# A change to a kernel

A Trainium2 kernel in raw Bass. Each change is traced through the code before it is run; then its result is given, and at the end why.

## The inputs

From the reference program:

~~~python
D_MODEL = 1024
BATCH = 1
SEQ = 512
DEPTH = 1
DEC_BATCH = 8
DEC_SEQ = 1
PAST_LEN = 4096
PAGE_SIZE = 128
RET_HEADS = 4
RET_QK_DIM = D_MODEL // 16
RET_V_DIM = D_MODEL // 8
RET_WIDTH = RET_HEADS * RET_V_DIM
CHUNK = 128
ROPE_BASE = 10000.0
POOL_WINDOWS = (2, 4, 8, 16)
POOL_GROUPS = len(POOL_WINDOWS)
POOL_WIDTH = D_MODEL - RET_WIDTH
POOL_GROUP_DIM = POOL_WIDTH // POOL_GROUPS
POOL_BUF = max(POOL_WINDOWS) - 1
Q_W = RET_HEADS * RET_QK_DIM
K_W = RET_HEADS * RET_QK_DIM
V_W = RET_WIDTH
G_W = RET_WIDTH
IN_WIDTH = Q_W + K_W + V_W + G_W + POOL_WIDTH
SPLITS = [Q_W, Q_W + K_W, Q_W + K_W + V_W, Q_W + K_W + V_W + G_W]
MIX_WIDTH = RET_WIDTH + POOL_WIDTH
N_EXPERTS = 64
TOP_K = 8
N_EXPERT_GROUPS = 8
TOP_GROUPS = 4
EXPERT_DIM = D_MODEL // 4
SHARED_DIM = EXPERT_DIM
ROUTE_SCALE = 2.5
MOE_BLOCK = 1024
EPS = 1e-6
kernel_name = 'hybrid_retention_pool_moe_step'
_drawn_inputs = setup_inputs
def setup_inputs(seed: int = 0) -> dict:
    key = jax.random.key(seed)
    ks = jax.random.split(key, 28)
    f32 = jnp.float32
    def nrm(k, shape, scale):
        return jax.random.normal(k, shape, f32) * scale
    return {
        'x_prompt': nrm(ks[0], (BATCH, SEQ, D_MODEL), 1.0),
        'x_sample': nrm(ks[1], (DEC_BATCH, DEC_SEQ, D_MODEL), 1.0),
        'c_prompt': nrm(ks[2], (BATCH, D_MODEL), 1.0),
        'c_sample': nrm(ks[3], (DEC_BATCH, D_MODEL), 1.0),
        'state_ret': nrm(ks[4], (DEPTH, DEC_BATCH, RET_HEADS, RET_QK_DIM, RET_V_DIM), 1.0),
        'state_pool': nrm(ks[5], (DEPTH, DEC_BATCH, POOL_BUF, POOL_WIDTH), 1.0),
        'norm1': 1.0 + nrm(ks[6], (DEPTH, D_MODEL), 0.02),
        'norm2': 1.0 + nrm(ks[7], (DEPTH, D_MODEL), 0.02),
        'norm_f': 1.0 + nrm(ks[8], (D_MODEL,), 0.02),
        'w_ada': nrm(ks[9], (DEPTH, D_MODEL, 6 * D_MODEL), 0.02),
        'b_ada': nrm(ks[10], (DEPTH, 6 * D_MODEL), 0.02),
        'w_in': nrm(ks[11], (DEPTH, D_MODEL, IN_WIDTH), D_MODEL ** -0.5),
        'w_out': nrm(ks[12], (DEPTH, MIX_WIDTH, D_MODEL), MIX_WIDTH ** -0.5),
        'w_pool': nrm(ks[13], (DEPTH, POOL_GROUPS, POOL_GROUP_DIM, POOL_GROUP_DIM), POOL_GROUP_DIM ** -0.5),
        'pool_scale': 1.0 + nrm(ks[14], (DEPTH, POOL_WIDTH), 0.1),
        'w_router': nrm(ks[15], (DEPTH, D_MODEL, N_EXPERTS), D_MODEL ** -0.5),
        'router_bias': nrm(ks[16], (DEPTH, N_EXPERTS), 0.01),
        'w_exp_gate': nrm(ks[17], (DEPTH, N_EXPERTS, D_MODEL, EXPERT_DIM), D_MODEL ** -0.5),
        'w_exp_up': nrm(ks[18], (DEPTH, N_EXPERTS, D_MODEL, EXPERT_DIM), D_MODEL ** -0.5),
        'w_exp_down': nrm(ks[19], (DEPTH, N_EXPERTS, EXPERT_DIM, D_MODEL), EXPERT_DIM ** -0.5),
        'w_sh_gate': nrm(ks[20], (DEPTH, D_MODEL, SHARED_DIM), D_MODEL ** -0.5),
        'w_sh_up': nrm(ks[21], (DEPTH, D_MODEL, SHARED_DIM), D_MODEL ** -0.5),
        'w_sh_down': nrm(ks[22], (DEPTH, SHARED_DIM, D_MODEL), SHARED_DIM ** -0.5),
    }
def setup_inputs(seed=0):
    import zlib
    import numpy as np
    out = dict(_drawn_inputs(seed))
    spreads = {}
    factors = {}
    for name, (base, spread) in spreads.items():
        noise = np.random.default_rng([zlib.crc32(name.encode()), seed]).standard_normal(out[name].shape)
        drawn = base * np.exp(spread * noise) if base else spread * noise
        out[name] = __import__('jax').numpy.asarray(drawn.astype(out[name].dtype))
    for name, factor in factors.items():
        out[name] = (out[name] * factor).astype(out[name].dtype)
    return out
~~~

## The kernel

This version passes the check below. Parts that the changes do not touch are left out, as marked.

~~~python
from contextlib import ExitStack
import numpy as np
import concourse.bass as bass
from concourse import mybir
F32 = mybir.dt.float32
BF16 = mybir.dt.bfloat16
I32 = mybir.dt.int32
ALU = mybir.AluOpType
ACT = mybir.ActivationFunctionType
AX_X = mybir.AxisListType.X
ds = bass.ds
P = 128
D = 1024
KD = D // P
SEQ = 512
NS = 8
NTOK = SEQ + NS
NT = 5
ROWS = [P, P, P, P, NS]
# ... lines 20 to 25 left out
PAD = 16
NE = 64
EF = 256
EPS = 1e-6
NCH = 12
ADA_ORDER = [2, 3, 0, 1, 8, 9, 4, 5, 6, 7, 10, 11]
FAR = 2048
ARENA = 53200
MAX_OVER = 66
NITEM = 4 + MAX_OVER + 10
NO_SLOT = 640
# ... lines 37 to 39 left out
LOOP_RANK = 51
def plan():
    ones = list(range(55, 64))
# ... lines 43 to 69 left out
FIRST_SLOTS = [0, 1, 3, 2, 4]
# ... lines 71 to 85 left out
SLOT, LOADS = ring()
# ... lines 87 to 99 left out
    out, at = [], 0
# ... lines 101 to 109 left out
C_SIZES = dict(ident=P, psel=P, rope=NT * 2 * 2 * QK, dmat=H * P, qdec=2 * P, kdec=H, gam=4, icnt=4 * 16,
               tri=P, ones=P, iota=NO_SLOT + P, tok=NT * 3, before=64, rowok=NT,
# ... lines 112 to 117 left out
C_W = _at
# ... lines 119 to 163 left out
    put("iota", np.tile(np.arange(NO_SLOT + P), (P, 1)))
# ... lines 165 to 169 left out
    put("before", np.tile((np.arange(8)[None, :] < np.arange(8)[:, None]).reshape(1, 64), (P, 1)))
# ... lines 171 to 174 left out
    put("islot", np.tile(np.arange(NITEM - 4), (P, 1)))
    second = np.stack([np.zeros(P)] + [p >= U * a for a in (1, 2, 3)], 1)
    put("offs", FAR + NTOK * second)
    put("bm", np.tile(np.arange(8), (P, 1)))
    put("bmul", np.tile(64.0 * np.arange(8), (P, 1)))
# ... lines 180 to 182 left out
    put("capr", np.tile(U * np.array(CAP), (P, 1)))
    return c
class Chain:
    def __init__(self, eng, sem, start=0):
        self.eng, self.sem, self.start, self.n = eng, sem, start, 0
    def do(self, ins):
        ins.then_inc(self.sem, 1)
        self.n += 1
    def settle(self):
        self.eng.wait_ge(self.sem, self.start + self.n)
    def link(self, ins):
        self.do(ins)
        self.settle()
def build(nc, I, O):
    ctx = ExitStack()
    with ctx:
        def sem(name):
            return ctx.enter_context(nc.semaphore(name))
        arena = ctx.enter_context(nc.sbuf_tensor("arena", [P, ARENA], F32))
        top = [0]
        def view(at, shape, dt=F32, rows=P):
            n = int(np.prod(shape))
            v = arena[0:rows, at:at + (n // 2 if dt == BF16 else n)]
            if dt != F32:
                v = v.bitcast(dt)
            if len(shape) == 2:
                v = v.rearrange("p (a b) -> p a b", b=shape[1])
            elif len(shape) == 3:
                v = v.rearrange("p (a b c) -> p a b c", b=shape[1], c=shape[2])
            elif len(shape) == 4:
                v = v.rearrange("p (a b c d) -> p a b c d", b=shape[1], c=shape[2], d=shape[3])
            return v
        def place(n):
            at = top[0]
# ... lines 217 to 219 left out
        CST = place(C_W)
# ... lines 221 to 224 left out
        bcA, bcB, bcG = (view(a, (D,)) for a in (bcA_at, bcB_at, bcG_at))
        hT_at = place(KD * NTOK)
        hT = view(hT_at, (KD, NTOK))
        hb_at = place(2 * D)
        hb = view(hb_at, (2, D))
        M = place(4 * NTOK + 4 * (PAD + NTOK) + 4 * NTOK + 8 * NTOK)
        W = place(18432)
        SM = place(64)
        csT_at = place(9 * KD)
        def const(name, n=None, rows=P):
            n = C_SIZES[name] if n is None else n
            at = CST + C_AT[name]
            if name in LATE:
                at = LATE_AT + C_AT[name] - C_W
            return arena[0:rows, at:at + n]
        LATE_AT = CST + C_AT["dmat"]
        ident = const("ident")
        rope = const("rope").rearrange("p (t c q d) -> p t c q d", t=NT, c=2, q=2)
        dmat = const("dmat").rearrange("p (h i) -> p h i", h=H)
        qdec = const("qdec").rearrange("p (a i) -> p a i", a=2)
        gam = const("gam").rearrange("p (s a) -> p s a", s=2)
# ... lines 246 to 252 stand in the diff
        pT = view(M + 4 * NTOK + 4 * (PAD + NTOK), (4, NTOK))
        catT = view(M + 8 * NTOK + 4 * (PAD + NTOK), (8, NTOK))
        xg = view(M, (2, D))
        xgT = [view(M + 2048 + i * 1024, (KD, P)) for i in range(2)]
        sel = [view(M + 4096 + i * 640, (NT, P), BF16) for i in range(2)]
        act_sg = view(M + 5376, (2, EF))
        act_t = view(M + 5888, (2, EF))
        act_a = view(M + 6400, (2, EF))
        aT = view(M + 6912, (2, 2, P))
        Y = view(M + 7424, (2, D))
# ... lines 263 to 295 left out
        def tiny(shape, dt=F32, rows=P):
            at = small[0]
# ... lines 298 to 304 left out
        rstd = tiny((8,))
        bst = tiny((H, 6))
# ... lines 307 to 314 stand in the diff
        top_a = view(small_route + 704, (40, 4))
        top_b = view(small_route + 864, (40, 4))
        top_c = view(small_route + 1024, (40, 2))
# ... lines 318 to 326 left out
        msk = view(small_route + 2424, (NT, NE), BF16)
        gsum = view(small_route + 2744, (8,))
        gates = rep
        gate_rest = biased
        over = view(small_route + 704, (8, NITEM - 4), rows=NE)
        ov_w = view(small_route + 1424, (2, NITEM - 4), rows=NE)
# ... lines 333 to 335 left out
        perm = view(scr + 128, (NE,), rows=NE)
        permcap = view(scr + 192, (NE,), rows=NE)
        cnt = view(scr + 256, (8,), rows=NE)
        present = view(scr + 264, (8,), rows=NE)
        place_o = view(scr + 272, (8,), rows=NE)
        thr = view(scr + 280, (8,), rows=NE)
# ... lines 342 to 345 left out
        erank = view(rt_at + 800, (NE,), I32, rows=1)
        table = view(rt_at + 864, (2, NITEM), I32, rows=1)
        nloop = view(rt_at + 1024, (4,), I32, rows=1)
# ... lines 349 to 356 left out
        tablef = view(bcA_at, (2, NITEM), rows=1)
        g2_sample = bcB[0:NS, :]
        bank = [ctx.enter_context(nc.psum_tensor(f"bank{i}", [P, 512], F32)) for i in range(8)]
# ... lines 360 to 367 left out
        s_rt, s_shw, s_nf = sem("router_in"), sem("shared_in"), sem("norm_f_in")
        s_sig_c, s_cs, s_csT, s_csTs = sem("c_sigmoid"), sem("c_silu"), sem("cT_done"), sem("cT_in_sbuf")
        s_adam, s_modv = sem("ada_products"), sem("mod_rows")
        s_ssq, s_var, s_std = sem("x_squares"), sem("x_var"), sem("x_std")
        s_bcm, s_bcs = sem("broadcast_products"), sem("broadcast_in_sbuf")
# ... lines 373 to 384 left out
        s_wo, s_x2, s_ssq2, s_var2, s_std2 = sem("out_products"), sem("x2"), sem("x2_squares"), sem("x2_var"), sem("x2_std")
        s_h2, s_h2T, s_h2Ts = sem("h2_rows_made"), sem("h2T_done"), sem("h2T_in_sbuf")
        s_rm, s_scr, s_msk, s_posm = sem("router_products"), sem("scores"), sem("chosen"), sem("slot_sums")
        s_ovx, s_ovm, s_ovw, s_tm, s_table = (sem(n) for n in ("extra_items", "extra_before", "extra_rows", "table_products", "table"))
        s_sel, s_selm, s_idx, s_sidx = sem("sel_ready"), sem("sel_done"), sem("idx_ready"), sem("scatter_idx")
        s_gat = [sem(f"gathered{i}") for i in range(2)]
        s_xT, s_xTs, s_gm, s_sg, s_a = sem("xT_done"), sem("xT_in_sbuf"), sem("gate_up_done"), sem("gate_sigmoid"), sem("a_ready")
        s_aT, s_aTs, s_dm, s_ya, s_yb = sem("aT_done"), sem("aT_in_sbuf"), sem("down_done"), sem("y_left"), sem("y_right")
# ... lines 393 to 398 stand in the diff
        s_frs, s_xn, s_ost = sem("x3_rstd"), sem("x3_times_norm_f"), sem("out_stored")
        s_dp, s_dl, s_de = sem("vector_steps"), sem("vector_loop_steps"), sem("vector_end_steps")
        s_ap, s_pp = sem("scalar_steps"), sem("pool_steps")
        s_init, s_zero_q, s_rzero = sem("sums_set"), sem("q_zeros"), sem("scores_set")
        def tcols(t):
            return slice(t * P, t * P + ROWS[t])
# ... lines 405 to 412 left out
        def wait_y_free(eng, n, before):
            if before is not None:
                eng.wait_ge(s_sca, before * 16 + 16)
# ... lines 416 to 422 stand in the diff
        @blk.sync
        def _(sp):
            sp.dma_start(c_sb[0:NS, :], I["c_sample"]).then_inc(s_c, 16)
            sp.dma_start(c_sb[NS:NS + 1, :], I["c_prompt"]).then_inc(s_c, 16)
            sp.dma_start(arena[:, CST:CST + 2 * P], I["consts"][:, 0:2 * P]).then_inc(s_const, 16)
            wa = I["w_ada"][0].rearrange("(p k) n -> p k n", k=KD)
            wi = I["w_in"][0].rearrange("(p k) n -> p k n", k=KD)
            def load_ada(c):
                at = ADA_ORDER[c] * 512
                sp.dma_start(ada[c], wa[:, :, at:at + 512]).then_inc(s_ada[c % 4], 16)
            load_ada(0)
            sp.dma_start(mod[0:9, :], I["b_ada"][0].partition_broadcast(9)).then_inc(s_bada, 16)
            sp.dma_start(nrm[:, 0, :], I["norm1"][0].partition_broadcast(9)).then_inc(s_nrm, 16)
            sp.dma_start(nrm[:, 1, :], I["norm2"][0].partition_broadcast(9)).then_inc(s_nrm, 16)
# ... lines 437 to 480 left out
            sp.dma_start(arena[:, LATE_AT:LATE_AT + C_ALL - C_W], I["consts"][:, C_W:C_ALL]).then_inc(s_late, 16)
# ... lines 482 to 492 left out
            sp.dma_start(w_rt, I["w_router"][0].rearrange("(p k) e -> p k e", k=KD)).then_inc(s_rt, 16)
            for i, name in enumerate(("w_sh_gate", "w_sh_up")):
# ... lines 495 to 506 stand in the diff
            def load_gate_up(e, q):
                for i in range(2):
                    sp.dma_start(gu_w[q][:, i].unsqueeze(1), eg[i][:, ds(e, 1)]).then_inc(s_guw[q], 16)
            def load_down(e, q):
                sp.dma_start(dn_w[q].unsqueeze(1), ed[:, ds(e, 1)]).then_inc(s_dnw[q], 16)
            def expert(r):
                return r if r < FIXED else sp.value_load(erank[0:1, r:r + 1], min_val=0, max_val=NE - 1)
            def store_shared(n):
# ... lines 515 to 546 stand in the diff
                    sp.wait_ge(s_dm, NT + w)
                    load_down(e, q)
                held = []
                for r, q, before in LOADS:
                    if before is not None and before == w:
                        e = expert(r)
                        sp.wait_ge(s_gm, NT + w + 1)
# ... lines 554 to 559 stand in the diff
                    pair = [sp.value_load(table[0:1, 0, ds(i * 4 + (2 * j + h - 4), 1)], min_val=0, max_val=NE - 1)
                            for h in range(2)]
# ... lines 562 to 564 left out
                    sp.wait_ge(s_dm, i * 2 + (NT + N_ST - 3 + j))
# ... lines 566 to 568 left out
            sp.wait_ge(s_yb, trips * 2 + (NT + N_ST))
            sp.wait_ge(s_sca, trips * 32 + (16 + 16 * N_ST))
            for t in range(NT):
                for half, to in enumerate((yin, yin2)):
                    at = half * NTOK + t * P
                    sp.dma_start(to[0:ROWS[t], t, :], sums[at:at + ROWS[t], :]).then_inc(s_yin[t], 16)
# ... lines 575 to 581 left out
        def _(pool):
# ... lines 583 to 611 left out
            for i in range(2):
                at = NTOK + 256 * i
# ... lines 614 to 663 left out
        def _(pe):
            mm = pe.matmul
# ... lines 666 to 672 left out
            def ada_rows(c):
                pe.wait_ge(s_ada[c % 4], 16 * (c // 4 + 1))
                if c >= 2:
                    pe.wait_ge(s_modv, c - 1)
                for h in range(2):
                    for j in range(4):
                        k = 2 * j + h
                        ins = mm(bank[ADA_BANK[c]][32 * j:32 * j + 9, :], csT[:, k, :], ada[c][:, k, :],
                                 start=(h == 0), stop=(h == 1), tile_position=(0, 32 * j))
                ins.then_inc(s_adam, 1)
# ... lines 683 to 687 left out
            def broadcast(n, i):
                for f in range(2):
                    if 0 < i < 5:
                        pe.wait_ge(s_bcs, 2 * (i - 1) + f + 1)
                    mm(bank[(3, 7)[f] if i < 5 else 4 + f][:, :], const("psel", rows=9), seg(n, 9)[:, f * 512:(f + 1) * 512],
                       start=True, stop=True).then_inc(s_bcm, 1)
# ... lines 694 to 871 left out
            def out_tile(t):
                b = 2 * ((t + 1) % 2)
                R = ROWS[t]
                if t >= 2:
                    pe.wait_ge(s_x2, 2 * (t - 1))
# ... lines 877 to 882 left out
                ins.then_inc(s_wo, 1)
            def h2_tile(t):
                R = ROWS[t]
                pe.wait_ge(s_h2, t + 1)
                if t >= 1:
                    pe.wait_ge(s_h2Ts, t)
                transposes(hb[0:R, t % 2, :], R, (4, 5), s_h2T)
            pe.wait_ge(s_pc, 8)
# ... lines 891 to 902 stand in the diff
                out = bv(gb, 2, EF)
                for k in range(4 * part, 4 * part + 4):
                    for c, m, q in cols:
# ... lines 906 to 909 left out
            def a_transposes(n, R, par):
                pe.wait_ge(s_a, n + 1)
                if not (isinstance(n, int) and n == 0):
                    pe.wait_ge(s_aTs, n)
                av = act_a[0:R, par, :].rearrange("p (q k) -> p k q", k=2)
                for k in range(2):
                    ins = pe.transpose(bank[6][:, k * P:k * P + R], av[:, k, :], ident[0:R, 0:R])
                ins.then_inc(s_aT, 1)
            def down(n, cols, par):
                pe.wait_ge(s_aTs, n + 1)
                if not (isinstance(n, int) and n == 0):
                    pe.wait_ge(s_ya, n)
                    pe.wait_ge(s_yb, n)
                for f in range(2):
                    for k in range(2):
                        for c, m, q in cols:
                            ins = mm(bank[2 + f][c:c + m, :], aT[:, par, k, c:c + m], dn_w[q][:, k, f * 512:(f + 1) * 512],
                                     start=(k == 0), stop=(k == 1), tile_position=(0, c))
                ins.then_inc(s_dm, 1)
            def down_sample(n, par):
# ... lines 930 to 934 left out
                ins.then_inc(s_dm, 1)
            def shared_gu(n, part):
                if part == 0:
                    pe.wait_ge(s_h2Ts, n + 1)
                    if n == 0:
                        pe.wait_ge(s_shw, 48)
                        pe.wait_ge(s_x2, 8)
                    if n >= 2:
                        pe.wait_ge(s_a, n - 1)
# ... lines 944 to 946 left out
                for k in range(4 * part, 4 * part + 4):
                    for j in range(4):
                        ins = mm(bank[0][32 * j:32 * j + NS, 0:P], hT[:, k, tcols(4)],
                                 sh_gu[:, j // 2, k, j % 2 * P:j % 2 * P + P],
                                 start=(k == 0), stop=(k == KD - 1), tile_position=(0, 32 * j))
# ... lines 952 to 970 stand in the diff
            for t in range(NT):
                for j in range(t + 1):
                    ins = mm(bank[7][:, t * NE:(t + 1) * NE], ones16 if j < t else tri16, msk[:, j, :],
                             start=(j == 0), stop=(j == t))
            for t in range(NT):
                mm(bank[7][0:NE, 320:321], msk[:, t, :], ones16[:, 0:1], start=(t == 0), stop=(t == NT - 1))
# ... lines 977 to 1006 stand in the diff
                        ins = mm(bank[7][c:c + m, 0:6], sel[par][:, t, c:c + m], info[par][g][:, t, :],
                                 start=(t == 0), stop=(t == NT - 1), tile_position=(0, c))
                ins.then_inc(s_selm, 1)
            def select_tiles(w):
                if w >= N_ST:
                    return [(0, 64, 0), (64, 64, 1)]
                return [(c, m, int(second_at(w) > 0 and c >= U * second_at(w))) for c, m, _ in lanes(w)]
# ... lines 1014 to 1036 left out
            def loop_item(i, j):
# ... lines 1038 to 1042 left out
                pe.wait_ge(s_a, n - 1)
                gate_up(xgT[j], LOOP_LANES[j], (j + NT) % 2, 0)
                select(w + 2, j, select_tiles(N_ST))
                a_transposes(n - 1, P, (j + NT - 1) % 2)
                gate_up(xgT[j], LOOP_LANES[j], (j + NT) % 2, 1)
                x_transposes(w + 1, 1 - j)
# ... lines 1049 to 1065 stand in the diff
            pe.wait_ge(s_table, 1)
            trips = pe.value_load(nloop[0:1, 0:1], min_val=1, max_val=NITEM // 4 - 2)
            with pe.Fori(1, trips + 1) as i:
# ... lines 1069 to 1075 left out
        def _(act):
            A = nc.scalar.activation
            ch = Chain(act, s_ap)
            act.wait_ge(s_c, 32)
            A(c_sg, c_sb, ACT.Sigmoid).then_inc(s_sig_c, 1)
            act.wait_ge(s_csT, 1)
            A(csT.rearrange("p k c -> p (k c)"), bank[0][:, 0:72], ACT.Copy).then_inc(s_csTs, 1)
            def broadcast_copies(i, dst):
                for f in range(2):
                    act.wait_ge(s_bcm, 2 * i + f + 1)
                    A(dst[:, f * 512:(f + 1) * 512], bank[(3, 7)[f] if i < 5 else 4 + f][:, :], ACT.Copy).then_inc(s_bcs, 1)
# ... lines 1087 to 1167 left out
            A(lrs[0:NS], lrs[0:NS], ACT.Sqrt).then_inc(s_ls, 1)
# ... lines 1169 to 1171 left out
            A(tri16, const("tri"), ACT.Copy).then_inc(s_ones, 1)
            broadcast_copies(4, bcB)
            for t in range(NT):
                R = ROWS[t]
                act.wait_ge(s_x2, 2 * t + 2)
                A(squares[0:R, :], x_sb[0:R, t, :], ACT.Square, accum_out=ss[0:R, t:t + 1]).then_inc(s_ssq2, 1)
                act.wait_ge(s_var2, t + 1)
# ... lines 1179 to 1190 stand in the diff
                    act.wait_ge(s_a, n - 1)
                if R == NS:
                    ch.do(A(act_sg[0:NS, par, 0:P], bank[par][0:NS, 0:P], ACT.Sigmoid))
                    A(act_sg[0:NS, par, P:EF], bank[par][32:32 + NS, 0:P], ACT.Sigmoid).then_inc(s_sg, 1)
                    return
                A(act_sg[0:R, par, :], bank[par][0:R, 0:EF], ACT.Sigmoid).then_inc(s_sg, 1)
            def aT_copy(n, R, par):
                act.wait_ge(s_aT, n + 1)
                if not (isinstance(n, int) and n < 2):
                    act.wait_ge(s_dm, n - 1)
                A(aT[:, par, :, 0:R], bank[6][:, 0:256].rearrange("p (k r) -> p k r", k=2)[:, :, 0:R],
                  ACT.Copy).then_inc(s_aTs, 1)
            def y_copy(n, R, par, before=None):
                act.wait_ge(s_dm, n + 1)
                wait_y_free(act, n, before)
                if R == NS:
                    ch.do(A(Y[0:NS, par, 0:256], bank[2][0:NS, 0:256], ACT.Copy))
                    A(Y[0:NS, par, 256:512], bank[2][32:32 + NS, 0:256], ACT.Copy).then_inc(s_ya, 1)
                    return
                A(Y[0:R, par, 0:512], bank[2][0:R, :], ACT.Copy).then_inc(s_ya, 1)
            def xT_copy(w, par):
                act.wait_ge(s_xT, w + 1)
                if not (isinstance(w, int) and w < 2):
                    act.wait_ge(s_gm, w + NT - 1)
                for i in range(2):
                    ins = A(xgT[par][:, 4 * i:4 * i + 4, :], bv(4 + i, 4, P), ACT.Copy)
# ... lines 1217 to 1235 stand in the diff
                np_ = (par + NT) % 2
                R = NS if first else P
# ... lines 1238 to 1244 left out
            act.wait_ge(s_table, 1)
# ... lines 1246 to 1266 left out
        def _(dve):
            V = nc.vector
            TT, TS, STT = V.tensor_tensor, V.tensor_scalar, V.scalar_tensor_tensor
# ... lines 1270 to 1275 left out
            def add_ada(c):
# ... lines 1277 to 1436 left out
            for t in range(NT):
                R = ROWS[t]
                dve.wait_ge(s_wo, t + 1)
# ... lines 1440 to 1447 left out
                for f in range(2):
                    c = slice(f * 512, (f + 1) * 512)
                    TT(x_sb[0:R, t, c], x_sb[0:R, t, c], wo_g[0:R, f, :], ALU.add).then_inc(s_x2, 1)
                variance(slice(t, t + 1), s_ssq2, t + 1, s_var2, s_std2, t + 1)
                ch.link(V.reciprocal(rstd[:, t:t + 1], rstd[:, t:t + 1]))
                if t >= 2:
# ... lines 1454 to 1460 stand in the diff
            ch.do(TT(top_a, g8[:, :, 0:4], g8[:, :, 4:8], ALU.max))
            ch.link(TT(top_b, g8[:, :, 0:4], g8[:, :, 4:8], ALU.min))
# ... lines 1463 to 1485 left out
            for t in range(NT):
                ch.do(V.match_replace(rep[:, t, :], v8[:, t, :], biased[:, t, :], 3.0 * NEG))
# ... lines 1488 to 1523 stand in the diff
                        in1=msk.rearrange("p t e -> p (t e)"), op0=ALU.add, op1=ALU.mult))
            ch.link(TS(posm, posm, 1.0, None, ALU.subtract))
            ch.link(V.tensor_copy(cnt[:, 0:1], bank[7][0:NE, 320:321]))
            dve.wait_ge(s_late, 16)
            ch.do(STT(out=rowkey, in0=bank[7][0:NE, 321:385], scalar=64.0, in1=const("krow", rows=NE),
                      op0=ALU.mult, op1=ALU.add))
# ... lines 1530 to 1586 stand in the diff
                c = loop[0]
                for g, (e, base, at, m) in enumerate(groups):
# ... lines 1589 to 1592 left out
            def choose_packed(w):
                if w >= N_ST:
                    choose_listed(w, w % 2, 2 * (w - N_ST))
                    return
                groups, at = [], 0
                for r, u, n in STEPS[w]:
                    e = r if r < FIXED else dve.value_load(erank[0:1, r:r + 1], min_val=0, max_val=NE - 1)
                    groups.append((e, u * U, at, n * U))
                    at += n * U
                choose(w, w % 2, groups)
# ... lines 1603 to 1609 left out
            def rows_of(w, par):
                dve.wait_ge(s_selm, w + 1)
                if not (isinstance(w, int) and w < 2):
                    dve.wait_ge(s_gat[par], (w - par) * 8)
                c = loop[0]
                c.link(V.tensor_reduce(got[:, par, :], bank[7][:, 0:6].rearrange("p (a b) -> p a b", b=3), AX_X, ALU.add))
                TS(gidx[:, par:par + 1], got[:, par, 0:1], float(FAR), None, ALU.add).then_inc(s_idx, 1)
            def take_rows(w, par, second):
                dve.wait_ge(s_idx, w + 1)
                if not (isinstance(w, int) and w < 2):
                    dve.wait_ge(s_sidx, w - 1)
                    dve.wait_ge(s_a, w + NT - 1)
# ... lines 1622 to 1624 left out
            def keep_rows(w, par):
                if not (isinstance(w, int) and w < 2):
# ... lines 1627 to 1640 stand in the diff
                take_rows(w, par, second)
                rows_of(w + 2, par)
                gated(n, P, np_, mgate[:, par:par + 1])
                y_copy(n - 1, NS if first else P, 1 - np_, None if isinstance(w, int) and w < 3 else w - 2)
                keep_rows(w, par)
# ... lines 1646 to 1651 stand in the diff
                loop[0] = Chain(dve, s_dl, i * DVE_STEPS - DVE_STEPS)
                for j in range(2):
# ... lines 1654 to 1659 left out
            dve.wait_ge(s_bcs, 12)
            def x3_rows(t):
# ... lines 1662 to 1666 left out
                TT(x_sb[0:R, t, :], x_sb[0:R, t, :], y, ALU.add).then_inc(s_x3, 1)
# ... lines 1668 to 1678 left out
def kernel(**inputs):
# ... lines 1680 to 1682 left out
    arrays, I, O = {}, {}, {}
# ... lines 1684 to 1686 left out
    for name in _INS + ["consts"]:
        a = arrays[f"in_{name}"]
        I[name] = nc.dram_tensor(f"in_{name}", a.shape, mybir.dt.from_np(a.dtype), kind="ExternalInput").ap()
    for name, shape in _OUTS.items():
        O[name] = nc.dram_tensor(f"out_{name}", shape, F32, kind="ExternalOutput").ap()
# ... lines 1692 to 1694 left out
~~~

## The check

Each version is built for the chip and then run in the instruction-level simulator with its race detector on. The run must end, and the outputs must be finite and agree with the reference within bounds. A version can fail by a data race, a semaphore race, a deadlock, NaN or inf, wrong values, a read of memory that it has not written, or a refusal by the build. The simulator fills memory that was never written with NaN and refuses most reads of bytes that still belong to an earlier tile. The race detector takes semaphore waits and drains, with what follows from them, as order. Queue order serves between TensorE's matmuls and transposes, except in the row-tile case below; on another engine it does not order a compute instruction's write after an earlier compute instruction's read, whatever the distance. It also counts as data races, when nothing orders them, two engines on one PSUM bank and 32-partition quadrant, reads included; two matmuls from different row tiles of one tiling mode into one bank and quadrant; and two Pool instructions in which different Q7 cores both read or both write the same 16 partitions, the cores being counted from each operand's start partition. A wait on an engine's compute instruction covers its earlier compute instructions. Most reads of SBUF or PSUM bytes last written under another tensor's name are refused, padding included.

## Change 1, to the kernel above

~~~diff
--- before.py
+++ after.py
@@ -246,7 +246,7 @@
         icnt = const("icnt").rearrange("p (g n) -> p g n", g=4)
         iota = const("iota")
         tokc = const("tok").rearrange("p (t c) -> p t c", t=NT)
-        ada_at = ([M, M + 4096, W, W + 4096] + 4 * [M + 8 * NTOK + 4 * (PAD + NTOK)] + 2 * [hT_at] + [W, W + 4096])
+        ada_at = ([M, M + 4096, W, W + 4096] + 4 * [M + 8 * NTOK + 4 * (PAD + NTOK)] + 2 * [hT_at] + 2 * [W + 8192])
         ada = [view(a, (KD, 512)) for a in ada_at]
         gT = view(M, (4, NTOK))
         uT = view(M + 4 * NTOK, (4, PAD + NTOK))
@@ -307,8 +307,8 @@
         mv = tiny((H, 2))
         lrs = tiny((H,))
         u8 = view(hb_at + 512, (512,), rows=NS)
-        w_rt = view(W + 8192 + 3072, (KD, NE))
         small_route = M + 2048
+        w_rt = view(small_route + 2816, (KD, NE))
         scores = view(small_route, (NT, NE))
         biased = view(small_route + 320, (NT, NE))
         rbias = view(small_route + 640, (NE,))
@@ -393,6 +393,7 @@
         s_sca, s_ysh = sem("scattered"), [sem("shared_stored0"), sem("shared_stored1")]
         s_guw = [sem(f"gate_up{i}_in") for i in range(NSLOT)]
         s_dnw = [sem(f"down_in{i}") for i in range(NSLOT)]
+        s_perm, s_erm, s_erank = sem("ranks"), sem("rank_products"), sem("rank_experts")
         s_late, s_zst, s_g2s = sem("late_constants_in"), sem("second_sums_zeroed"), sem("sample_gate_kept")
         s_yin = [sem(f"sums_in{i}") for i in range(NT)]
         s_x3, s_fs, s_fv, s_fsd, s_out = (sem(n) for n in ("x3", "x3_squares", "x3_var", "x3_std", "out_rows"))
@@ -416,7 +417,7 @@
             elif n >= 2:
                 eng.wait_ge(s_ysh[n % 2], 16 * ((n - 2) // 2 + 1))
         H1_BANKS = ((4, 5), (6, 0))
-        ADA_BANK = (1, 2, 1, 2, 3, 7, 3, 7, 3, 7, 4, 5)
+        ADA_BANK = (1, 2, 1, 2, 3, 7, 3, 7, 3, 7, 7, 7)
         def seg(n, rows):
             return mod[0:rows, n * D:(n + 1) * D]
         blk = ctx.enter_context(nc.Block())
@@ -495,12 +496,12 @@
                 sp.dma_start(sh_gu[:, i],
                              I[name][0].rearrange("(p k) f -> p k f", k=KD)).then_inc(s_shw, 16)
             sp.dma_start(sh_dn, I["w_sh_down"][0].rearrange("(p k) n -> p k n", k=2)).then_inc(s_shw, 16)
+            load_ada(10)
             for t in range(NT):
                 sp.wait_ge(s_h2, t + 1)
                 sp.dma_start(h2_dram[t * P:t * P + ROWS[t], :], hb[0:ROWS[t], t % 2, :]).then_inc(s_h2st[t % 2], 16)
-                if t == 2:
-                    sp.wait_ge(s_wo, NT)
-                    load_ada(10)
+                if t == 1:
+                    sp.wait_ge(s_adam, 11)
                     load_ada(11)
             eg = [I[n][0].rearrange("e (p k) f -> p e k f", k=KD) for n in ("w_exp_gate", "w_exp_up")]
             ed = I["w_exp_down"][0].rearrange("e (p k) n -> p e k n", k=2)
@@ -515,32 +516,32 @@
                 sp.wait_ge(s_ya, n + 1)
                 sp.wait_ge(s_yb, n + 1)
                 sp.dma_start(sums[n * P:n * P + ROWS[n], :], Y[0:ROWS[n], n % 2, :]).then_inc(s_ysh[n % 2], 16)
-            sp.wait_ge(s_adam, NCH)
+            sp.wait_ge(s_wo, NT)
             for n in range(2):
+                if n == 1:
+                    sp.wait_ge(s_adam, NCH)
                 load_gate_up(n, FIRST_SLOTS[n])
                 load_down(n, FIRST_SLOTS[n])
             sp.wait_ge(s_h2, NT)
-            sp.wait_ge(s_bcs, 10)
+            sp.wait_ge(s_bcs, 12)
+            sp.wait_ge(s_g2s, 1)
             load_gate_up(2, FIRST_SLOTS[2])
+            load_down(2, FIRST_SLOTS[2])
             store_shared(0)
             store_shared(1)
-            sp.wait_ge(s_table, 1)
+            sp.wait_ge(s_erank, 1)
+            early = [expert(LOADS[n][0]) for n in (3, 4)]
             store_shared(2)
             sp.wait_ge(s_gm, NT)
-            early = [expert(LOADS[n][0]) for n in (3, 4)]
             load_gate_up(early[0], FIRST_SLOTS[3])
             load_gate_up(early[1], FIRST_SLOTS[4])
             store_shared(3)
-            sp.wait_ge(s_bcs, 12)
-            sp.wait_ge(s_g2s, 1)
-            load_down(2, FIRST_SLOTS[2])
             sp.wait_ge(s_h2st[0], 48)
             sp.wait_ge(s_h2st[1], 32)
             load_down(early[1], FIRST_SLOTS[4])
-            store_shared(4)
             sp.wait_ge(s_dm, NT)
             load_down(early[0], FIRST_SLOTS[3])
-            sp.dma_start(bcA, I["norm_f"].partition_broadcast(P)).then_inc(s_nf, 16)
+            store_shared(4)
             held = []
             for w in range(N_ST + 1):
                 for e, q in held:
@@ -554,6 +555,8 @@
                         load_gate_up(e, q)
                         held.append((e, q))
             assert not held
+            sp.wait_ge(s_table, 1)
+            sp.dma_start(bcA, I["norm_f"].partition_broadcast(P)).then_inc(s_nf, 16)
             trips = sp.value_load(nloop[0:1, 0:1], min_val=1, max_val=NITEM // 4 - 2)
             with sp.Fori(1, trips + 1) as i:
                 for j in range(2):
@@ -891,12 +894,25 @@
             pe.wait_ge(s_bcs, 10)
             pe.wait_ge(s_wout, 16)
             pe.wait_ge(s_cat, NT)
+            def router(t):
+                pe.wait_ge(s_h2Ts, t + 1)
+                if t == 0:
+                    pe.wait_ge(s_rt, 16)
+                for k in range(KD):
+                    ins = mm(bank[6 if t < 3 else 7][0:ROWS[t], t * NE:(t + 1) * NE], hT[:, k, tcols(t)], w_rt[:, k, :],
+                             start=(k == 0), stop=(k == KD - 1))
+                ins.then_inc(s_rm, 1)
             out_tile(0)
             out_tile(1)
+            ada_rows(10)
             h2_tile(0)
             out_tile(2)
+            router(0)
             h2_tile(1)
             out_tile(3)
+            pe.wait_ge(s_modv, 11)
+            ada_rows(11)
+            router(1)
             h2_tile(2)
             out_tile(4)
             def gate_up(xT, cols, gb, part):
@@ -952,19 +968,19 @@
                 if part:
                     ins.then_inc(s_gm, 1)
             shared_gu(0, 0)
+            router(2)
             h2_tile(3)
             shared_gu(0, 1)
             h2_tile(4)
+            router(3)
             shared_gu(1, 0)
-            pe.wait_ge(s_h2Ts, NT)
-            pe.wait_ge(s_rt, 16)
-            for t in range(NT):
-                for k in range(KD):
-                    ins = mm(bank[6][0:ROWS[t], t * NE:(t + 1) * NE], hT[:, k, tcols(t)], w_rt[:, k, :],
-                             start=(k == 0), stop=(k == KD - 1))
-            ins.then_inc(s_rm, 1)
-            ada_rows(10)
-            ada_rows(11)
+            router(4)
+            pe.wait_ge(s_modv, NCH)
+            broadcast(5, 5)
+            pe.wait_ge(s_scr, 1)
+            a_transposes(0, ROWS[0], 0)
+            pe.wait_ge(s_x2, 10)
+            down(0, [(0, P, 2)], 0)
             shared_gu(1, 1)
             pe.wait_ge(s_msk, 1)
             pe.wait_ge(s_ones, 1)
@@ -977,30 +993,27 @@
             for t in range(NT):
                 ins = mm(bank[7][0:NE, 321:385], ones16[:, 0:NE], msk[:, t, :], start=(t == 0), stop=(t == NT - 1))
             ins.then_inc(s_posm, 1)
-            pe.wait_ge(s_scr, NT)
-            a_transposes(0, ROWS[0], 0)
-            pe.wait_ge(s_x2, 10)
-            down(0, [(0, P, 2)], 0)
             shared_gu(2, 0)
-            shared_gu(2, 1)
-            pe.wait_ge(s_ovx, 1)
-            mm(bank[7][0:NE, 385:386], const("tri", NE, rows=NE), cnt[:, 1:2], start=True, stop=True).then_inc(s_ovm, 1)
             a_transposes(1, ROWS[1], 1)
             down(1, [(0, P, 2)], 1)
-            shared_gu(3, 0)
-            pe.wait_ge(s_ovw, 1)
-            NO = NITEM - 4
-            mm(bank[7][0:1, 0:NE], const("ecol", rows=NE), perm, start=True, stop=True)
-            mm(bank[7][0:1, NE:NE + NO], const("ecol", rows=NE), ov_w[:, 0, :], start=True, stop=True)
-            mm(bank[7][0:1, NE + NO:NE + 2 * NO], const("ones", 1, rows=NE), ov_w[:, 1, :], start=True, stop=True)
-            mm(bank[7][0:1, NE + 2 * NO:NE + 2 * NO + 1], cnt[:, 1:2], const("ones", 1, rows=NE),
-               start=True, stop=True).then_inc(s_tm, 1)
-            shared_gu(3, 1)
+            pe.wait_ge(s_perm, 1)
+            pe.wait_ge(s_bcs, 12)
+            mm(bank[4][0:1, 8:8 + NE], const("ecol", rows=NE), perm, start=True, stop=True).then_inc(s_erm, 1)
+            shared_gu(2, 1)
+            def listed_before():
+                pe.wait_ge(s_ovx, 1)
+                pe.wait_ge(s_erank, 1)
+                mm(bank[4][0:NE, 385:386], const("tri", NE, rows=NE), cnt[:, 1:2], start=True, stop=True).then_inc(s_ovm, 1)
+            def listed_rows():
+                pe.wait_ge(s_ovw, 1)
+                at, NO = 8 + NE, NITEM - 4
+                mm(bank[4][0:1, at:at + NO], const("ecol", rows=NE), ov_w[:, 0, :], start=True, stop=True)
+                mm(bank[4][0:1, at + NO:at + 2 * NO], const("ones", 1, rows=NE), ov_w[:, 1, :], start=True, stop=True)
+                mm(bank[4][0:1, at + 2 * NO:at + 2 * NO + 1], cnt[:, 1:2], const("ones", 1, rows=NE),
+                   start=True, stop=True).then_inc(s_tm, 1)
             def select(w, par, tiles):
                 pe.wait_ge(s_sel, w + 1)
-                if isinstance(w, int) and w == 0:
-                    pe.wait_ge(s_table, 1)
-                else:
+                if not (isinstance(w, int) and w == 0):
                     pe.wait_ge(s_idx, w)
                 for c, m, g in tiles:
                     for t in range(NT):
@@ -1049,17 +1062,19 @@
                 for _, _, q in LOOP_LANES[1 - j]:
                     pe.wait_ge(s_dnw[q], i * 16 + 16 * (uses(q) - 1 + j))
                 down(n - 1, LOOP_LANES[1 - j], (j + NT - 1) % 2)
+            select(0, 0, select_tiles(0))
+            shared_gu(3, 0)
             a_transposes(2, P, 0)
             down(2, [(0, P, 2)], 0)
-            select(0, 0, select_tiles(0))
+            select(1, 1, select_tiles(1))
+            shared_gu(3, 1)
+            listed_before()
             shared_gu(4, 0)
             a_transposes(3, P, 1)
             shared_gu(4, 1)
             down(3, [(0, P, 2)], 1)
-            select(1, 1, select_tiles(1))
-            pe.wait_ge(s_modv, NCH)
-            broadcast(5, 5)
-            pe.wait_ge(s_bcs, 12)
+            listed_rows()
+            pe.wait_ge(s_table, 1)
             x_transposes(0, 0)
             for w in range(N_ST):
                 item(w)
@@ -1179,12 +1194,10 @@
                 A(rstd[0:R, t:t + 1], rstd[0:R, t:t + 1], ACT.Sqrt).then_inc(s_std2, 1)
                 if t >= 1:
                     hT_copies(ROWS[t - 1], t - 1, s_h2Ts, s_h2T)
+            act.wait_ge(s_rzero, 1)
+            act.wait_ge(s_rm, 3)
+            A(scores[:, 0:3, :].rearrange("p t e -> p (t e)"), bank[6][:, 0:3 * NE], ACT.Sigmoid).then_inc(s_scr, 1)
             hT_copies(NS, 4, s_h2Ts, s_h2T)
-            act.wait_ge(s_rm, 1)
-            act.wait_ge(s_rzero, 1)
-            for t in range(NT):
-                R = ROWS[t]
-                A(scores[0:R, t, :], bank[6][0:R, t * NE:(t + 1) * NE], ACT.Sigmoid).then_inc(s_scr, 1)
             def gate_sigmoid(n, R, par):
                 act.wait_ge(s_gm, n + 1)
                 if not (isinstance(n, int) and n < 2):
@@ -1217,19 +1230,22 @@
                     if i == 1:
                         ins.then_inc(s_xTs, 1)
             gate_sigmoid(0, P, 0)
-            gate_sigmoid(1, P, 1)
+            act.wait_ge(s_rm, NT)
+            for t in (3, 4):
+                A(scores[0:ROWS[t], t, :], bank[7][0:ROWS[t], t * NE:(t + 1) * NE], ACT.Sigmoid).then_inc(s_scr, 1)
+            broadcast_copies(5, bcG)
             aT_copy(0, P, 0)
             y_copy(0, P, 0)
-            gate_sigmoid(2, P, 0)
+            gate_sigmoid(1, P, 1)
             aT_copy(1, P, 1)
             y_copy(1, P, 1)
-            gate_sigmoid(3, P, 1)
+            gate_sigmoid(2, P, 0)
             aT_copy(2, P, 0)
             y_copy(2, P, 0)
+            gate_sigmoid(3, P, 1)
+            aT_copy(3, P, 1)
             gate_sigmoid(4, NS, 0)
-            aT_copy(3, P, 1)
             y_copy(3, P, 1)
-            broadcast_copies(5, bcG)
             xT_copy(0, 0)
             def item(w, par, first=False):
                 n = w + NT
@@ -1454,7 +1470,41 @@
                     dve.wait_ge(s_h2T, t - 1)
                     dve.wait_ge(s_h2st[t % 2], 16 * (t // 2))
                 h_rows(t, bcA if t < 4 else seg(4, NS), bcB if t < 4 else seg(3, NS), s_h2)
-            dve.wait_ge(s_scr, NT)
+                if t in (1, 3):
+                    add_ada(10 + t // 2)
+            dve.wait_ge(s_modv, NCH)
+            dve.wait_ge(s_h2, NT)
+            V.tensor_copy(g2_sample, seg(5, NS)).then_inc(s_g2s, 1)
+            def gated(n, R, par, gate=None):
+                dve.wait_ge(s_sg, n + 1)
+                if not (isinstance(n, int) and n < 2):
+                    dve.wait_ge(s_aT, n - 1)
+                c = loop[0]
+                if R == NS:
+                    for j in range(2):
+                        cols = slice(j * P, (j + 1) * P)
+                        c.link(TT(act_t[0:NS, par, cols], act_sg[0:NS, par, cols], bank[par][32 * j:32 * j + NS, 0:P], ALU.mult))
+                        ins = TT(act_a[0:NS, par, cols], act_t[0:NS, par, cols], bank[par][64 + 32 * j:64 + 32 * j + NS, 0:P], ALU.mult)
+                        c.do(ins) if j == 0 else ins.then_inc(s_a, 1)
+                    return
+                c.link(TT(act_t[0:R, par, :], act_sg[0:R, par, :], bank[par][0:R, 0:EF], ALU.mult))
+                if gate is None:
+                    ins = TT(act_a[0:R, par, :], act_t[0:R, par, :], bank[par][0:R, EF:2 * EF], ALU.mult)
+                else:
+                    ins = STT(out=act_a[0:R, par, :], in0=act_t[0:R, par, :], scalar=gate, in1=bank[par][0:R, EF:2 * EF],
+                              op0=ALU.mult, op1=ALU.mult)
+                ins.then_inc(s_a, 1)
+            def y_copy(n, R, par, before=None):
+                dve.wait_ge(s_dm, n + 1)
+                wait_y_free(dve, n, before)
+                if R == NS:
+                    loop[0].do(V.tensor_copy(Y[0:NS, par, 512:768], bank[2][64:64 + NS, 0:256]))
+                    V.tensor_copy(Y[0:NS, par, 768:1024], bank[2][96:96 + NS, 0:256]).then_inc(s_yb, 1)
+                    return
+                V.tensor_copy(Y[0:R, par, 512:1024], bank[3][0:R, :]).then_inc(s_yb, 1)
+            loop = [ch]
+            gated(0, P, 0)
+            dve.wait_ge(s_scr, 3)
             dve.wait_ge(s_sca, 16)
             ch.link(TT(biased, scores, rbias.unsqueeze(1).broadcast_to([P, NT, NE]), ALU.add))
             g8 = biased.rearrange("p t (g m) -> p (t g) m", m=8)
@@ -1488,36 +1538,12 @@
             ch.settle()
             ch.link(TT(rep, rep, biased, ALU.not_equal))
             TT(msk, rep, const("rowok").unsqueeze(2).broadcast_to([P, NT, NE]), ALU.mult).then_inc(s_msk, 1)
-            def gated(n, R, par, gate=None):
-                dve.wait_ge(s_sg, n + 1)
-                if not (isinstance(n, int) and n < 2):
-                    dve.wait_ge(s_aT, n - 1)
-                c = loop[0]
-                if R == NS:
-                    for j in range(2):
-                        cols = slice(j * P, (j + 1) * P)
-                        c.link(TT(act_t[0:NS, par, cols], act_sg[0:NS, par, cols], bank[par][32 * j:32 * j + NS, 0:P], ALU.mult))
-                        ins = TT(act_a[0:NS, par, cols], act_t[0:NS, par, cols], bank[par][64 + 32 * j:64 + 32 * j + NS, 0:P], ALU.mult)
-                        c.do(ins) if j == 0 else ins.then_inc(s_a, 1)
-                    return
-                c.link(TT(act_t[0:R, par, :], act_sg[0:R, par, :], bank[par][0:R, 0:EF], ALU.mult))
-                if gate is None:
-                    ins = TT(act_a[0:R, par, :], act_t[0:R, par, :], bank[par][0:R, EF:2 * EF], ALU.mult)
-                else:
-                    ins = STT(out=act_a[0:R, par, :], in0=act_t[0:R, par, :], scalar=gate, in1=bank[par][0:R, EF:2 * EF],
-                              op0=ALU.mult, op1=ALU.mult)
-                ins.then_inc(s_a, 1)
-            def y_copy(n, R, par, before=None):
-                dve.wait_ge(s_dm, n + 1)
-                wait_y_free(dve, n, before)
-                if R == NS:
-                    loop[0].do(V.tensor_copy(Y[0:NS, par, 512:768], bank[2][64:64 + NS, 0:256]))
-                    V.tensor_copy(Y[0:NS, par, 768:1024], bank[2][96:96 + NS, 0:256]).then_inc(s_yb, 1)
-                    return
-                V.tensor_copy(Y[0:R, par, 512:1024], bank[3][0:R, :]).then_inc(s_yb, 1)
-            loop = [ch]
-            gated(0, P, 0)
             dve.wait_ge(s_msk, 1)
+            y_copy(0, P, 0)
+            ch.link(TT(gates, scores, msk, ALU.mult))
+            ch.link(V.tensor_reduce(gsum[:, 0:NT], gates, AX_X, ALU.add))
+            ch.link(TS(gsum[:, 0:NT], gsum[:, 0:NT], 1e-30, None, ALU.max))
+            ch.link(V.reciprocal(gsum[:, 0:NT], gsum[:, 0:NT]))
             dve.wait_ge(s_posm, 1)
             pos_bank = bank[7][:, 0:NT * NE].rearrange("p (t e) -> p t e", e=NE)
             ch.link(STT(out=posm.rearrange("p t e -> p (t e)"), in0=bank[7][:, 0:NT * NE], scalar=1.0,
@@ -1530,57 +1556,53 @@
             ch.link(STT(out=cnt[:, 3:4], in0=cnt[:, 0:1], scalar=64.0, in1=const("kcol", rows=NE), op0=ALU.mult, op1=ALU.add))
             ch.link(TS(ahead, rowkey, cnt[:, 3:4], None, ALU.is_gt))
             ch.link(V.tensor_reduce(cnt[:, 4:5], ahead, AX_X, ALU.add))
-            ch.link(TS(perm, const("iota", NE, rows=NE), cnt[:, 4:5], None, ALU.is_equal))
-            ch.link(TT(permcap, perm, const("capr", rows=NE), ALU.mult))
-            ch.link(V.tensor_reduce(cnt[:, 5:6], permcap, AX_X, ALU.add))
-            ch.link(TS(thr, const("bmul", rows=NE), cnt[:, 5:6], None, ALU.add))
-            ch.link(TT(present, cnt[:, 0:1].broadcast_to([NE, 8]), thr, ALU.is_gt))
-            V.tensor_reduce(cnt[:, 1:2], present, AX_X, ALU.add).then_inc(s_ovx, 1)
+            TS(perm, const("iota", NE, rows=NE), cnt[:, 4:5], None, ALU.is_equal).then_inc(s_perm, 1)
             gated(1, P, 1)
-            add_ada(10)
-            y_copy(0, P, 0)
-            dve.wait_ge(s_ovm, 1)
-            ch.link(V.tensor_copy(cnt[:, 2:3], bank[7][0:NE, 385:386]))
-            ch.link(TS(place_o, const("bm", rows=NE), cnt[:, 2:3], None, ALU.add))
-            ch.link(TT(over, const("islot", rows=NE).unsqueeze(1).broadcast_to([NE, 8, NITEM - 4]),
-                       place_o.unsqueeze(2).broadcast_to([NE, 8, NITEM - 4]), ALU.is_equal))
-            ch.link(TT(over, over, present.unsqueeze(2).broadcast_to([NE, 8, NITEM - 4]), ALU.mult))
-            ch.link(V.tensor_reduce(ov_w[:, 0, :], over.rearrange("p b s -> p s b"), AX_X, ALU.add))
-            ch.link(TS(place_o, thr, float(NO_SLOT), None, ALU.subtract))
-            ch.link(TT(over, over, place_o.unsqueeze(2).broadcast_to([NE, 8, NITEM - 4]), ALU.mult))
-            V.tensor_reduce(ov_w[:, 1, :], over.rearrange("p b s -> p s b"), AX_X, ALU.add).then_inc(s_ovw, 1)
-            add_ada(11)
-            dve.wait_ge(s_modv, NCH)
-            V.tensor_copy(g2_sample, seg(5, NS)).then_inc(s_g2s, 1)
-            gated(2, P, 0)
-            y_copy(1, P, 1)
-            ch.link(TT(gates, scores, msk, ALU.mult))
-            ch.link(V.tensor_reduce(gsum[:, 0:NT], gates, AX_X, ALU.add))
-            ch.link(TS(gsum[:, 0:NT], gsum[:, 0:NT], 1e-30, None, ALU.max))
-            ch.link(V.reciprocal(gsum[:, 0:NT], gsum[:, 0:NT]))
             ch.link(TT(gates, gates, gsum[:, 0:NT].unsqueeze(2).broadcast_to([P, NT, NE]), ALU.mult))
             ch.link(TS(gates, gates, 2.5, None, ALU.mult))
             ch.link(V.tensor_copy(gate_parts[:, :, 0, :], gates))
             ch.link(TT(gate_rest, gates, gate_parts[:, :, 0, :], ALU.subtract))
             ch.link(V.tensor_copy(gate_parts[:, :, 1, :], gate_rest))
             ch.link(TT(gate_parts[:, :, 2, :], gate_rest, gate_parts[:, :, 1, :], ALU.subtract))
-            NO = NITEM - 4
-            dve.wait_ge(s_tm, 1)
-            ch.do(V.tensor_copy(erank, bank[7][0:1, 0:NE]))
-            ch.do(V.tensor_copy(tablef[:, 0, 0:4], bank[7][0:1, LOOP_RANK:LOOP_RANK + 4]))
-            ch.do(V.memset(tablef[:, 1, 0:4], 0.0))
-            ch.do(V.tensor_copy(tablef[:, 0, 4:NITEM], bank[7][0:1, NE:NE + NO]))
-            ch.do(TS(tablef[:, 1, 4:NITEM], bank[7][0:1, NE + NO:NE + 2 * NO], float(NO_SLOT), None, ALU.add))
-            ch.do(TS(nloop[:, 1:2], bank[7][0:1, NE + 2 * NO:NE + 2 * NO + 1], 3.0, None, ALU.add))
-            ch.settle()
-            ch.do(V.tensor_copy(table, tablef))
-            ch.do(TS(nloop[:, 2:3], nloop[:, 1:2], 2, None, ALU.logical_shift_right))
             for i in range(2):
                 for g in range(2):
                     ch.do(V.tensor_copy(info[i][g][:, :, 0:3], tokc))
             ch.settle()
-            TS(nloop[:, 0:1], nloop[:, 2:3], 1.0, None, ALU.add).then_inc(s_table, 1)
-            dve.wait_ge(s_table, 1)
+            def rank_table():
+                dve.wait_ge(s_erm, 1)
+                V.tensor_copy(erank, bank[4][0:1, 8:8 + NE]).then_inc(s_erank, 1)
+                dve.wait_ge(s_erank, 1)
+            def listed_counts():
+                dve.wait_ge(s_perm, 1)
+                ch.link(TT(permcap, perm, const("capr", rows=NE), ALU.mult))
+                ch.link(V.tensor_reduce(cnt[:, 5:6], permcap, AX_X, ALU.add))
+                ch.link(TS(thr, const("bmul", rows=NE), cnt[:, 5:6], None, ALU.add))
+                ch.link(TT(present, cnt[:, 0:1].broadcast_to([NE, 8]), thr, ALU.is_gt))
+                V.tensor_reduce(cnt[:, 1:2], present, AX_X, ALU.add).then_inc(s_ovx, 1)
+            def listed_rows():
+                dve.wait_ge(s_ovx, 1)
+                dve.wait_ge(s_ovm, 1)
+                ch.link(V.tensor_copy(cnt[:, 2:3], bank[4][0:NE, 385:386]))
+                ch.link(TS(place_o, const("bm", rows=NE), cnt[:, 2:3], None, ALU.add))
+                ch.link(TT(over, const("islot", rows=NE).unsqueeze(1).broadcast_to([NE, 8, NITEM - 4]),
+                           place_o.unsqueeze(2).broadcast_to([NE, 8, NITEM - 4]), ALU.is_equal))
+                ch.link(TT(over, over, present.unsqueeze(2).broadcast_to([NE, 8, NITEM - 4]), ALU.mult))
+                ch.link(V.tensor_reduce(ov_w[:, 0, :], over.rearrange("p b s -> p s b"), AX_X, ALU.add))
+                ch.link(TS(place_o, thr, float(NO_SLOT), None, ALU.subtract))
+                ch.link(TT(over, over, place_o.unsqueeze(2).broadcast_to([NE, 8, NITEM - 4]), ALU.mult))
+                V.tensor_reduce(ov_w[:, 1, :], over.rearrange("p b s -> p s b"), AX_X, ALU.add).then_inc(s_ovw, 1)
+            def listed_table():
+                at, NO = 8 + NE, NITEM - 4
+                dve.wait_ge(s_tm, 1)
+                ch.do(V.tensor_copy(tablef[:, 0, 0:4], bank[4][0:1, 8 + LOOP_RANK:12 + LOOP_RANK]))
+                ch.do(V.memset(tablef[:, 1, 0:4], 0.0))
+                ch.do(V.tensor_copy(tablef[:, 0, 4:NITEM], bank[4][0:1, at:at + NO]))
+                ch.do(TS(tablef[:, 1, 4:NITEM], bank[4][0:1, at + NO:at + 2 * NO], float(NO_SLOT), None, ALU.add))
+                ch.do(TS(nloop[:, 1:2], bank[4][0:1, at + 2 * NO:at + 2 * NO + 1], 3.0, None, ALU.add))
+                ch.settle()
+                ch.do(V.tensor_copy(table, tablef))
+                ch.link(TS(nloop[:, 2:3], nloop[:, 1:2], 2, None, ALU.logical_shift_right))
+                TS(nloop[:, 0:1], nloop[:, 2:3], 1.0, None, ALU.add).then_inc(s_table, 1)
             def choose(w, par, groups):
                 if not (isinstance(w, int) and w < 2):
                     dve.wait_ge(s_selm, w - 1)
@@ -1627,14 +1649,20 @@
                     dve.wait_ge(s_sca, (w - 1) * 16 + 16)
                 V.tensor_copy(sidx[:, par:par + 1], midx[:, par:par + 1]).then_inc(s_sidx, 1)
             choose_packed(0)
+            choose_packed(1)
+            rank_table()
+            y_copy(1, P, 1)
+            gated(2, P, 0)
+            rows_of(0, 0)
+            listed_counts()
+            choose_packed(2)
+            y_copy(2, P, 0)
+            rows_of(1, 1)
             gated(3, P, 1)
-            choose_packed(1)
-            y_copy(2, P, 0)
-            rows_of(0, 0)
-            choose_packed(2)
+            listed_rows()
             gated(4, NS, 0)
             y_copy(3, P, 1)
-            rows_of(1, 1)
+            listed_table()
             def item(w, par, second, first=False):
                 n = w + NT
                 np_ = (par + NT) % 2
@@ -1646,6 +1674,7 @@
             for w in range(N_ST):
                 item(w, w % 2, second_at(w), first=(w == 0))
                 choose_packed(w + 3)
+            dve.wait_ge(s_table, 1)
             trips = dve.value_load(nloop[0:1, 0:1], min_val=1, max_val=NITEM // 4 - 2)
             DVE_STEPS = 14
             with dve.Fori(1, trips + 1) as i:
~~~

### Trace

1. Hunks in order.
 - `ada[10]` and `ada[11]` both move to W+8192 (4096 floats). `w_rt` moves to small_route+2816, which is M+4864..M+5376.
 - New semaphores are `s_perm`, `s_erm` and `s_erank`. ADA_BANK 10 and 11 become bank 7.
 - SP: ada loads come earlier, the wait on `s_wo` replaces one on `s_adam`, `s_erank` gates the early experts, and norm_f into `bcA` follows the LOADS loop.
 - PE: the router goes per tile (bank 6 for t<3, bank 7 for t=3,4), ada rows move in among the out tiles, broadcast 5 comes earlier, and the list products go to bank 4.
 - ACT: scores come in three writes, and broadcast copies 5 come earlier.
 - DVE: `add_ada` runs at t=1 and t=3, gates come before posm, `choose_packed(0)` and `(1)` precede `rank_table`, and the listing comes later.

2. New `w_rt` bytes. `gsum` ends at small_route+2752 and `act_sg` starts at M+5376, so 512 floats fit. `sel[1]` covers M+4736..M+5056 and overlaps, but `choose_packed(1)` follows `dve.wait_ge(s_scr, 3)`. ACT's last two scores wait for `s_rm` NT, so the router has read `w_rt`. The old owner is `pT` (M+4224..M+6304). The waits ahead of the load are in left-out lines, so that order is not visible here.

3. W+8192 shared by two loads. Is chunk 11 loaded over chunk 10 too early? SP has `sp.wait_ge(s_adam, 11)` before `load_ada(11)`, and the eleventh increment is `ada_rows(10)`'s last matmul. Slot 1's load waits for `s_adam` NCH. Earlier owners of W+8192..W+12288 are not printed.

4. Bank 7. Before `ada_rows(10)` its last reader is broadcast copy 4, closed by `pe.wait_ge(s_bcs, 10)`. `ada_rows(11)` follows `pe.wait_ge(s_modv, 11)`. Does `router(3)` write bank 7 while DVE's `add_ada(11)` still reads it, given that the wait for NCH stands later? `router(3)` follows `h2_tile(4)`, which waits for `s_h2` 5. DVE makes that row after the t=3 `add_ada(11)`, and a wait on an engine's compute instruction covers its earlier compute instructions, so it is ordered. The position sums wait for `s_msk`, behind `s_scr` 3 and thus behind ACT's bank 7 reads. `select(0)` lost its `s_table` wait, but `s_sel` 1 comes after DVE's posm, cnt and rowkey reads.

5. Banks 4, 5 and 6. `broadcast(5, 5)` writes 4 and 5 after `router(4)` has waited for `s_h2Ts` 5, the last copy out. The erm product waits for `s_bcs` 12. `listed_before` waits for `s_erank`. The listed rows wait for `s_ovw`, after DVE read column 385. Columns: ranks 8..72, lists 72..148 and 148..224, count 224; none meets 385. A later `start=True` clears bits, not data, as the Trainium skill states for PSUM, so ranks at 59..63 remain for `listed_table`. `x_transposes(0)` follows `pe.wait_ge(s_table, 1)`. Bank 6: `a_transposes(0)` waits for `s_scr` 1, ACT's read of it.

6. Deadlock walk over the out tiles. PE `ada_rows(10)` needs only the SP load. DVE t=1 then adds it, and SP t=1 waits for `s_adam` 11 with PE already past. `ada_rows(11)` needs that load and `s_modv` 11; DVE t=3 needs `s_wo` 4, issued before it. `router(1)` needs hT copy 1, which ACT makes at t=2 after x2 of tile 2, available from `out_tile(2)`. ACT waits for `s_rm` 3 before hT copy 4; `router(2)` precedes `h2_tile(4)`. No cycle.

7. Shared experts. `gated(0)` precedes DVE's `s_scr` 3 wait, so `a_transposes(0)` gets `s_a` 1. ACT reaches `aT_copy(0)` after broadcast copies 5, whose products PE has issued. `gated(1)` needs `s_sg` 2, from ACT after `y_copy(0)`; PE has passed `shared_gu(1,1)`. Middle: PE `select(1)` needs `s_idx` 1, DVE `rows_of(0)`, after `gated(2)`, whose `s_gm` 3 comes from `shared_gu(2,1)` earlier. End: `a_transposes(3)` needs `gated(3)`, preceded by `rows_of(1)` on `s_selm` 2, met. PE `listed_rows` needs `s_ovw`, after `gated(3)` and `s_ovm`; `listed_table` then needs `s_tm`, met.

8. SP stores. DVE `y_copy(2)` needs store 0 and `y_copy(3)` needs store 1; both precede the `s_erank` wait. The copy of tile 4 needs `s_ysh[0]` at 32, from store 2, before `s_gm` NT. Store 4 now follows `s_dm` NT, which does not depend on it.

9. Scores. Three increments match `s_scr` 3. Unwritten rows of tile 4 rely on the zeros, and ACT waits for `s_rzero` before any write.

10. Scratch reordered. `over` (704..1312) and `ov_w` (1424..1576) are now written after the gates. `gates` is dead once `gate_parts` is made, and those steps are linked. `sel[0]` takes small_route 2048..2368, clear of both; `gsum`, under `sel[1]`, is last read before the choosing. `xgT[0]` over scores and `over` is written only after `s_table`. The offsets of `rep`, `gate_parts` and `scr` are left out.

11. Is `erank` read too early? `choose_packed(0)` and `(1)` value_load it for r >= FIXED, before `rank_table`. STEPS and FIXED are left out. SP loads ranks 0..2 by number, consistent with the first steps being fixed, yet this is not proven. `choose_packed(2)` follows `dve.wait_ge(s_erank, 1)`.

12. Is `table` read before DVE's moved `s_table` wait? `choose_listed` first runs at w+3 = N_ST. Each item's `rows_of(w + 2)` waits for `s_selm` 3 or more, and PE issues that select after its own `s_table` wait, so the order follows.

13. `bcA`: `tablef` is written after `dve.wait_ge(s_h2, NT)`; norm_f loads after `s_table`, which follows the settled copy to `table`. `g2_sample` in `bcB` is written after the same `s_h2` wait. `bcG` is overwritten after `s_rm` NT, which lies behind DVE's x2 of tile 4.

14. Weighing. No printed line gives a fault. The riskiest new access is `router(3)` writing bank 7 after `add_ada(11)`'s read, closed by `h2_tile(4)`'s wait for `s_h2` 5. What stays open lies in unprinted lines: earlier owners of W+8192 and `pT`, the offsets of `rep`, `gate_parts` and `scr`, and STEPS against FIXED. The forecast is a pass; if it fails, a data race on a moved buffer is likeliest.

Verdict before the run: it passes the check (chance of passing: 72 in 100).

### Result

The version passed the check. It also gave the right result on a Trainium2 chip.

## Why change 1 passed

A near version failed with a data race:

~~~text
PsumBankConflict: PSUM bank conflict (core 0): PE WRITE(bank6) and the earlier Activation READ(bank6) both use PSUM bank 6, partitions 0-31, and nothing orders them: the earlier instruction is Activation instruction #102 and engine PE is only synchronized with Activation instructions through #101.
Prior Instruction I-6195 : ACT Activation wait:S[router_products]>=3 out=[dt.float32@arena_set+26141:[[53200, 128], [1, 192]]] in=[dt.float32@bank6_set:[[512, 128], [1, 192]], 0, 1, 0] func=ActivationFunctionType.Sigmoid  update:S[scores]++1
[cut]
~~~

From that version to this one (the hunks that bear on the fault; 5 others are left out):

~~~diff
--- before.py
+++ after.py
@@ -900,5 +900,5 @@
                     pe.wait_ge(s_rt, 16)
                 for k in range(KD):
-                    ins = mm(bank[6][0:ROWS[t], t * NE:(t + 1) * NE], hT[:, k, tcols(t)], w_rt[:, k, :],
+                    ins = mm(bank[6 if t < 3 else 7][0:ROWS[t], t * NE:(t + 1) * NE], hT[:, k, tcols(t)], w_rt[:, k, :],
                              start=(k == 0), stop=(k == KD - 1))
                 ins.then_inc(s_rm, 1)
@@ -978,4 +978,5 @@
             pe.wait_ge(s_modv, NCH)
             broadcast(5, 5)
+            pe.wait_ge(s_scr, 1)
             a_transposes(0, ROWS[0], 0)
             pe.wait_ge(s_x2, 10)
@@ -1195,7 +1199,4 @@
             A(scores[:, 0:3, :].rearrange("p t e -> p (t e)"), bank[6][:, 0:3 * NE], ACT.Sigmoid).then_inc(s_scr, 1)
             hT_copies(NS, 4, s_h2Ts, s_h2T)
-            def scores_tile(t):
-                act.wait_ge(s_rm, t + 1)
-                A(scores[0:ROWS[t], t, :], bank[6][0:ROWS[t], t * NE:(t + 1) * NE], ACT.Sigmoid).then_inc(s_scr, 1)
             def gate_sigmoid(n, R, par):
                 act.wait_ge(s_gm, n + 1)
@@ -1229,7 +1230,8 @@
                     if i == 1:
                         ins.then_inc(s_xTs, 1)
-            scores_tile(3)
             gate_sigmoid(0, P, 0)
-            scores_tile(4)
+            act.wait_ge(s_rm, NT)
+            for t in (3, 4):
+                A(scores[0:ROWS[t], t, :], bank[7][0:ROWS[t], t * NE:(t + 1) * NE], ACT.Sigmoid).then_inc(s_scr, 1)
             broadcast_copies(5, bcG)
             aT_copy(0, P, 0)
~~~

The tight place is `router(3)`. Its matmuls start after `pe.wait_ge(s_h2Ts, t + 1)`, a wait for 4, which ACT meets with the hT copy of tile 3, the last copy inside its loop. ACT's next instruction is the sigmoid over `bank[6][:, 0:3 * NE]`, which waits for `s_rzero` 1 and `s_rm` 3, so nothing orders that read before `router(3)`.

The near version put every tile in `bank[6]`. Its message fits: the prior instruction is Activation #102, waiting `S[router_products]>=3` and reading 192 columns of bank 6, while PE was synchronized through #101. The PE instruction is not named; it is likely the first matmul of `router(3)`. `router(4)` waits for `s_h2Ts` 5, whose copy follows the sigmoid.

Here `bank[6 if t < 3 else 7]` sends tiles 3 and 4 to bank 7, and their sigmoids read it only after `act.wait_ge(s_rm, NT)`. Bank 6 is next written by `a_transposes(0)`, behind `pe.wait_ge(s_scr, 1)`. In the kernel before the change, one `s_rm` increment came after all five tiles.

The deciding rule is the check's and the message's: two engines on one bank and quadrant need an order, disjoint columns included. The Trainium skill's PSUM page reports the collision on trn2 silicon.

The trace in hindsight. The forecast was right. Step 4 decided the most: `router(3)` may write bank 7 because `h2_tile(4)` waits for `s_h2` 5, and DVE makes that row after `add_ada(11)`. Step 5 closed the next bank 6 writer with `s_scr` 1. Neither says why tile 3 is kept off bank 6, where `s_h2Ts` 4 stops one ACT instruction short of the sigmoid.

Steps 2, 3, 10 and 11 left open the order before the `w_rt` load, earlier owners of W+8192, the offsets of `rep`, `gate_parts` and `scr`, and STEPS against FIXED. The simulator pass settles these for the checker; the chip's right result shows no harm in that run.

To carry over. When a product over several tiles is split so that another engine reads the first tiles early, check each later tile's write to the same bank and quadrant: its wait must reach that read, not just the instruction before it.
